# A change to a kernel

A Trainium2 kernel in raw Bass for eight cores. Each change is traced through the code before it is run; then its result is given, and at the end why.

## The inputs

From the reference program:

~~~python
D_MODEL = 1024
BATCH = 1
SEQ = 2048
DEPTH = 1
CONV_WIDTH = D_MODEL
CONV_K = 3
MLA_HEADS = 8
QK_NOPE = 128
QK_ROPE = 64
V_HEAD = 128
Q_LORA = 384
KV_LORA = 256
MLA_WIDTH = MLA_HEADS * V_HEAD
ROPE_THETA = 10000.0
Q_BLOCK = 128
EPS = 1e-6
_SEGMENTS = [CONV_WIDTH, CONV_WIDTH, CONV_WIDTH, CONV_WIDTH,
             Q_LORA, KV_LORA, QK_ROPE, MLA_WIDTH,
             D_MODEL, D_MODEL]
N_IN = int(sum(_SEGMENTS))
SPLIT_POINTS = [int(v) for v in np.cumsum(_SEGMENTS)[:-1]]
kernel_name = "hybrid_conv_mla_gated_merge"
_drawn_inputs = setup_inputs
def setup_inputs(seed: int = 0) -> dict:
    key = jax.random.key(seed)
    ks = jax.random.split(key, 20)
    f32 = jnp.float32
    def w(k, shape, fan_in):
        return jax.random.normal(k, shape, f32) * (fan_in ** -0.5)
    def gain(k, shape):
        return 1.0 + 0.01 * jax.random.normal(k, shape, f32)
    x = jax.random.normal(ks[0], (BATCH, SEQ, D_MODEL), f32)
    c = jax.random.normal(ks[1], (BATCH, D_MODEL), f32)
    positions = jnp.broadcast_to(jnp.arange(SEQ, dtype=jnp.int32)[None, :], (BATCH, SEQ))
    return {
        "x": x,
        "c": c,
        "positions": positions,
        "w_ada": w(ks[2], (DEPTH, D_MODEL, 3 * D_MODEL), D_MODEL) * 0.1,
        "b_ada": 0.01 * jax.random.normal(ks[3], (DEPTH, 3 * D_MODEL), f32),
        "g_pre": gain(ks[4], (DEPTH, D_MODEL)),
        "w_in": w(ks[5], (DEPTH, D_MODEL, N_IN), D_MODEL),
        "conv_w": w(ks[6], (DEPTH, CONV_K, CONV_WIDTH), CONV_K),
        "w_conv_out": w(ks[7], (DEPTH, CONV_WIDTH, D_MODEL), CONV_WIDTH),
        "g_q": gain(ks[8], (DEPTH, Q_LORA)),
        "w_uq": w(ks[9], (DEPTH, Q_LORA, MLA_HEADS * (QK_NOPE + QK_ROPE)), Q_LORA),
        "g_kv": gain(ks[10], (DEPTH, KV_LORA)),
        "w_ukv": w(ks[11], (DEPTH, KV_LORA, MLA_HEADS * (QK_NOPE + V_HEAD)), KV_LORA),
        "w_mla_out": w(ks[12], (DEPTH, MLA_WIDTH, D_MODEL), MLA_WIDTH),
        "w_out": w(ks[13], (DEPTH, D_MODEL, D_MODEL), D_MODEL),
        "g_post": gain(ks[14], (DEPTH, D_MODEL)),
    }
def setup_inputs(seed=0):
    import zlib
    import numpy as np
    out = dict(_drawn_inputs(seed))
    spreads = {}
    factors = {'b_ada': 5.474,
     'g_pre': 8.0,
     'g_q': 22.993,
     'w_uq': 6.15,
     'g_kv': 24.445,
     'w_ukv': 3.416,
     'w_mla_out': 3.444,
     'g_post': 64.0}
    for name, (base, spread) in spreads.items():
        noise = np.random.default_rng([zlib.crc32(name.encode()), seed]).standard_normal(out[name].shape)
        drawn = base * np.exp(spread * noise) if base else spread * noise
        out[name] = __import__('jax').numpy.asarray(drawn.astype(out[name].dtype))
    for name, factor in factors.items():
        out[name] = (out[name] * factor).astype(out[name].dtype)
    return out
~~~

## The kernel

This version passes the check below. Parts that the changes do not touch are left out, as marked.

~~~python
from contextlib import ExitStack
import numpy as np
import concourse.bass as bass
from concourse import mybir
CORES = 8
P = 128
SEQ, D = 2048, 1024
KD = D // P
SB = SEQ // P
RUN = P // CORES
OWN = SB * RUN
TB = OWN // P
# ... lines 13 to 15 left out
EXT = OWN + HALO
EXT_AT = [*range(0, EXT - P, P), EXT - P]
HEADS, NOPE, ROPE, VD = 8, 128, 64, 128
HALF = ROPE // 2
Q_LORA, KV_LORA = 384, 256
KQ, KL = Q_LORA // P, KV_LORA // P
KVW = KV_LORA + ROPE
# ... lines 23 to 26 left out
CH = 512
# ... lines 28 to 44 left out
    for _ in range(n - 1):
# ... lines 46 to 58 left out
UNITS = []
TILES = []
FIRST = 5
# ... lines 62 to 64 left out
GKV_IN, HMASK_IN, INVF_IN = (D, KV_LORA), (D + KV_LORA, HALO), (D + KV_LORA + HALO, HALF)
# ... lines 66 to 69 left out
    at = START_LOADS.index
    when = {(n, k): max(at(("xt", n)), at(("scale", k)) + 1, at(("kw", 2 * k // KD))) for n in range(FIRST) for k in range(KD)}
    return sorted(when, key=lambda p: (when[p], p[0], p[1]))
START_PRODUCTS = start_products()
START_FIRST, START_LAST = {}, {}
for _n, _k in START_PRODUCTS:
# ... lines 76 to 78 left out
W_TILES = []
def _unit(kind, i, tile=None):
    if tile is not None and tile not in W_TILES:
        W_TILES.append(tile)
        TILES.append(tile)
    UNITS.append((kind, i, W_TILES.index(tile) if tile is not None else None))
def _behind(*work):
    EXTRA.setdefault(len(UNITS) - 1, []).append(work)
def _plan():
# ... lines 88 to 94 left out
    for i in range(KD):
        for kind in "vcbz":
# ... lines 97 to 102 left out
            if kind == "z" or (kind == "b" and i % 2):
                TILES.append(("stat", stat))
                stat += 1
        if 1 <= i <= KL + 1:
            _unit("kvb", i - 1)
    for j in range(KD):
        _unit("ga", j, ("w1", w1 + j))
# ... lines 110 to 126 stand in the diff
            _behind("square", 2 * j - 2, 2 * j)
    w1 += KD
    for pair in range(HEADS // 2):
        _unit("q", pair, ("uq", pair))
        if pair == 0:
# ... lines 132 to 138 left out
        if pair in (0, 2):
            _unit("kt", (2 + pair // 2, KL))
    for j in range(KD):
# ... lines 142 to 146 left out
        if j in (1, 2, 4, 5, 7):
            first = {1: 4, 2: 6, 4: 8, 5: 10, 7: 12}[j]
# ... lines 149 to 151 left out
    for j in range(KD):
# ... lines 153 to 155 left out
        if j == 2:
            _behind("high", 3)
            _behind("low", 2)
        if j == 5:
            _behind("low", 3)
        if j in (0, 1, 3, 4):
            _unit("kt", (2 + j // 3, j % 3))
    for first in (0, HEADS // 4):
# ... lines 164 to 169 stand in the diff
TAB_UNITS = range(SB - 5, SB)
W_FINAL = len(W_TILES)
for _t in [("uv", i) for i in range(2)] + [("mo", i) for i in range(KD)] + [("wo", i) for i in range(KD)]:
    W_TILES.append(_t)
    TILES.append(_t)
UNIT_AT = {(kind, i): n for n, (kind, i, _) in enumerate(UNITS)}
# ... lines 176 to 178 left out
for _n, (_, _, _j) in enumerate(UNITS):
    if _j is not None:
        LAST_USE[_j] = _n
N_UNITS = len(UNITS)
# ... lines 183 to 195 left out
for _kind, _i, _ in UNITS:
# ... lines 197 to 203 left out
def latent_columns(i):
    n = ROPE if i == KL else P
    return slice(i * P, i * P + n), slice(i * D, i * D + KD * n), n
F_EARLY = 2
# ... lines 208 to 219 stand in the diff
    GROUPS.append([_keys[i:i + 4] for i in range(0, len(_keys), 4)])
CHUNK_N, BANK_USE = {}, {}
_uses = [0] * 4
for _ch in CHUNKS:
    for _b, _c, _bank, _, _ in _ch:
        CHUNK_N[_b, _c] = len(CHUNK_N)
# ... lines 226 to 230 left out
for _u, _g in enumerate(GROUPS):
    for _i, _keys in enumerate(_g):
        for _b, _, _ in _keys:
# ... lines 234 to 237 left out
for _u, _g in enumerate(GROUPS):
# ... lines 239 to 241 left out
def attention_steps():
    steps = [("scores", -1, i) for i in range(len(CHUNKS[0]))]
    late = []
    for u in range(len(A_UNITS)):
        n_s = len(CHUNKS[u + 1]) if u + 1 < len(A_UNITS) else 0
        done = late
        late = []
        for i in range(max(len(GROUPS[u]) + 1, n_s)):
# ... lines 250 to 253 left out
            if 1 <= i <= len(GROUPS[u]):
                steps.append(("sum", u, i - 1))
                if done:
                    steps.append(("out", u, done.pop(0)))
                late += [b for b, j, _ in GROUPS[u][i - 1] if j == b]
        for b in done:
            steps.append(("out", u, b))
# ... lines 261 to 266 stand in the diff
    if _s[0] == "turn":
        P_LAST[_s[1]] = max(P_LAST.get(_s[1], 0), _n)
def build(nc, xo, xtok, pos, cst, crow, gkv, invf, hmask, wada, xall, xt, w1, kvw, uq, qr, uk, uv, mo, wo, out):
    with ExitStack() as ctx:
        sem = lambda name: ctx.enter_context(nc.semaphore(name))
        sems = lambda name, n: [sem(f"{name}{i}") for i in range(n)]
        psum = ctx.enter_context(nc.psum_tensor("psum", [P, 8, CH], F32))
        base = (nc.sbuf_base + 63) // 64 * 64
        def at(name, kib, shape, dt=F32):
            return nc.alloc_sbuf_tensor_at(name, [P] + list(shape), dt, offset=base + int(kib * 1024))
        ones = at("ones", 0, [P])
        ident = at("ident", 0.5, [P])
# ... lines 279 to 283 left out
        g_col = at("g_col", 1.9375, [KD])
# ... lines 285 to 297 left out
        gg = at("gg", 9.5625, [D])
# ... lines 299 to 304 left out
        R = 13.5625
        raw_a = at("raw", R, [RAW, 1024])
        ol_lo = at("ol_lo", R, [KL, HEADS, OWN], F32R)
# ... lines 308 to 314 left out
        pt_hi = at("pt_hi", R + 16, [3, CH], F32R)
        pt_lo = at("pt_lo", R + 22, [3, CH], F32R)
# ... lines 317 to 330 left out
        ol_hi = at("ol_hi", R, [KL, HEADS, OWN], F32R)
        R += 16
        x_raw = [at(f"x_raw{n}", R + 4 * n, [1024]) for n in range(4)]
        h_hi = at("h_hi", R, [KD, EXT], F32R)
        h_lo = at("h_lo", R + 9, [KD, EXT], F32R)
        kw_lo = at("kw_lo", R + 18, [KD, KVW], F32R)
# ... lines 337 to 360 left out
        kw_hi = at("kw_hi", R + 38, [KD, KVW], F32R)
# ... lines 362 to 367 left out
        y_hi = at("y_hi", R, [KD, OWN], F32R)
        y_lo = at("y_lo", R + 8, [KD, OWN], F32R)
        gate_a = at("gate_a", R + 16, [KD, OWN])
        q_sq = at("q_sq", R + 20, [KQ, OWN])
        pos_i = at("pos_i", R, [TABLE], I32)
        pos_f = at("pos_f", R + 0.125, [TABLE])
        inv_f = at("inv_f", R + 37.75, [HALF])
# ... lines 375 to 381 stand in the diff
        kT_lo = at("kT_lo", R + 16, [KL, SEQ], F32R)
        kn_hi = at("kn_hi", R + 32, [SB, KV_LORA], F32R)
        kn_lo = at("kn_lo", R + 48, [SB, KV_LORA], F32R)
# ... lines 385 to 388 left out
        o_hi = at("o_hi", R + 40, [HEADS, OWN], F32R)
        o_lo = at("o_lo", R + 48, [HEADS, OWN], F32R)
        m_hi = at("m_hi", R + 56, [KD, OWN], F32R)
        m_lo = at("m_lo", R + 64, [KD, OWN], F32R)
# ... lines 393 to 404 left out
        x_in = sems("x_in", FIRST)
# ... lines 406 to 434 left out
        diag_ready = sem("diag_ready")
# ... lines 436 to 438 left out
        whi = sem("whi")
        wlo = sem("wlo")
        wo_used = sem("wo_used")
        kw_hi_r = sem("kw_hi_r")
        kw_lo_r = sem("kw_lo_r")
        p_full = sem("p_full")
# ... lines 445 to 460 left out
        kn_lo_r = sem("kn_lo_r")
# ... lines 462 to 469 left out
        t_free = sems("t_free", 2)
        pt_hi_r = sem("pt_hi_r")
        pv_done = sem("pv_done")
        iv_step = sem("iv_step")
        acc_free = sem("acc_free")
        ol_hi_r = sem("ol_hi_r")
        f_full = sem("f_full")
        f_free = sems("f_free", 8)
        og_hi_r = sem("og_hi_r")
# ... lines 479 to 481 left out
        m_lo_r = sem("m_lo_r")
# ... lines 483 to 491 left out
        def wait_free(eng, n):
            eng.wait_ge(p_free[n % 8], n // 8 + 1)
        def free(ins, n):
            ins.then_inc(p_free[n % 8], 1)
        def unit(*key):
            return UNIT_AT[key]
        def w_split(j):
            if j < W_FINAL:
                slot = (j - FIRST) % RING
                return w_hi[:, slot, :], w_lo[:, slot, :]
            f = j - W_FINAL
            return f_hi[:, f % RING_F, :], f_lo[:, f % RING_F, :]
        def w_buffer_free(eng, j):
# ... lines 505 to 507 left out
            if j < W_FINAL:
                eng.wait_ge(p_full, LAST_USE[j - RING] + 1)
# ... lines 510 to 534 left out
        for n, (kind, i, _) in enumerate(UNITS):
            if kind in ("v", "z", "zz", "kt", "q", "qrt", "qt"):
                ACT_UNITS[n] = len(ACT_UNITS) + 1
        def key_columns(k):
            half = 2 * D
# ... lines 540 to 543 left out
        def _(sp):
# ... lines 545 to 572 left out
            def load_start(t):
# ... lines 574 to 576 left out
                elif kind == "kw":
                    for part in range(KL + 1):
                        _, part_i, width = latent_columns(part)
                        first = part_i.start + i * KD // 2 * width
# ... lines 581 to 638 left out
        def _(pool):
# ... lines 640 to 687 left out
        def _(act):
# ... lines 689 to 739 left out
            def y_high(i):
                act.wait_ge(y_ready, i + 1)
                act.activation(y_hi[:, i, :], y_t[:, i % 2, :], ACT.Copy).then_inc(yhi_r, 1)
            def key_extra(what, first=0, end=0):
# ... lines 744 to 756 left out
                elif what == "high":
                    blocks = slice(4 * first, 4 * first + 4)
                    act.wait_ge(lat_n, 4 * first + 4)
                    act.activation(kn_hi[:, blocks, :], lat[:, blocks, :], ACT.Copy).then_inc(kn_hi_r, 1)
            place = START
            for n, (kind, i, _) in enumerate(UNITS):
# ... lines 763 to 767 left out
                if kind == "qlat":
                    act.wait_ge(p_full, n + 1)
                    act.activation(q_lat[:, i, :], bank(n)[:, 0:OWN], ACT.Copy)
                    free(act.activation(q_sq[:, i, :], bank(n)[:, 0:OWN], ACT.Square), n)
                elif kind == "v":
# ... lines 773 to 775 left out
                    act.wait_ge(p_full, n + 1)
                    if i >= 2:
                        wait_free(act, unit("c", i - 2))
# ... lines 779 to 789 left out
                elif kind in ("z", "zz"):
                    act.wait_ge(p_full, n + 1)
                    if kind == "zz" and i < 2:
                        wait_free(act, unit("z", KD - 2 + i))
                        act.wait_ge(rotated, 2 * TB)
                    elif i >= 2:
                        wait_free(act, unit(kind, i - 2))
# ... lines 797 to 799 left out
                elif kind in ("ga", "gb"):
# ... lines 801 to 805 left out
                    act.wait_ge(p_full, n + 1)
# ... lines 807 to 810 left out
                elif kind == "gg":
                    act.wait_ge(p_full, n + 1)
                    free(act.activation(gg[:, i * CH:(i + 1) * CH], bank(n), ACT.Copy), n)
                elif kind == "kvb":
                    cols, _, width = latent_columns(i)
                    act.wait_ge(p_full, n + 1)
# ... lines 817 to 824 left out
                elif kind == "kt":
# ... lines 826 to 828 left out
                    act.wait_ge(p_full, n + 1)
                    act.activation(dst, bank(n), ACT.Copy).then_inc(u_act, 1)
                elif kind == "q":
                    act.wait_ge(p_full, n + 1)
                    if i == 0:
                        act.wait_ge(wlo, DEEP_LAST - FIRST + 1)
                    act.activation(qd_hi[:, two_heads(i), :], bank(n).rearrange("p (h t) -> p h t", h=2), ACT.Copy).then_inc(u_act, 1)
                elif kind == "qrt":
                    tb, half = i
                    act.wait_ge(p_full, n + 1)
                    act.activation(turned_rows(tb, half), bank(n).rearrange("p (b n) -> p b n", b=8), ACT.Copy).then_inc(u_act, 1)
                elif kind == "qt":
                    pair, a = i
                    act.wait_ge(p_full, n + 1)
# ... lines 843 to 848 left out
            def exponentials(u, first, end):
                for b, c, s_bank, off, w in CHUNKS[u][first:end]:
                    if c == 0:
                        act.wait_ge(nm_ready, b + 1)
                    if off == 0 and u >= 2:
                        act.wait_ge(t_full, P_LAST[u - 2] + 1)
                    act.activation(probs[:, u % 2, off:off + w], psum[:, s_bank, 0:w], ACT.Exp,
                                   bias=neg_max[:, b:b + 1], scale=SCALE,
                                   accum_out=row_sum[:, b, c:c + 1]).then_inc(s_free[s_bank], 1)
            exponentials(0, 0, len(CHUNKS[0]))
            for what, u, i in STEPS:
                if what == "turn":
                    k, g = TURNS[what, u, i], GROUP_N[u, i]
                    w = P * len(GROUPS[u][i])
                    act.wait_ge(t_full, k + 1)
                    if g >= 3:
                        act.wait_ge(pv_done, GROUP_END[g - 3] + 1)
# ... lines 866 to 871 stand in the diff
                    k = TURNS[what, u, i]
                    act.wait_ge(t_full, k + 1)
                    for a in range(KL):
# ... lines 875 to 881 stand in the diff
                act.wait_ge(f_free[h % 4], h // 4 + 1)
                act.activation(o_hi[:, h, :], o_g[:, h, :], ACT.Copy).then_inc(og_hi_r, 1)
            prepare(W_TILES[W_FINAL + 4])
            for n in range(KD):
                prepare(W_TILES[W_FINAL + RING_F + n])
                act.wait_ge(m_ready, n + 1)
                act.activation(m_hi[:, n, :], m_a2[:, n, :], ACT.Copy).then_inc(m_hi_r, 1)
# ... lines 889 to 891 left out
            for tb in range(TB):
                for f in range(2):
# ... lines 894 to 897 left out
                    act.activation(sq_o[:, f, :], psum[:, q, :], ACT.Square, accum_out=o_ss[:, tb, f:f + 1]).then_inc(o_sq_r, 1)
# ... lines 899 to 901 left out
        def _(dve):
            def newton(r, root, mean, step, done):
                dve.reciprocal(r, root).then_inc(step, 1)
                dve.wait_ge(step, done + 1)
                dve.scalar_tensor_tensor(out=root, in0=r, scalar=-0.5, in1=r, op0=ALU.mult, op1=ALU.mult).then_inc(step, 1)
                dve.wait_ge(step, done + 2)
                dve.tensor_tensor(root, root, mean, ALU.mult).then_inc(step, 1)
                dve.wait_ge(step, done + 3)
                dve.scalar_tensor_tensor(out=r, in0=root, scalar=1.5, in1=r, op0=ALU.add, op1=ALU.mult).then_inc(step, 1)
                dve.wait_ge(step, done + 4)
# ... lines 912 to 919 left out
            def prepare(t):
# ... lines 921 to 923 left out
                elif t in W_AT:
# ... lines 925 to 927 left out
                    dve.wait_ge(whi, j - FIRST + 1)
# ... lines 929 to 931 left out
            def tree(half):
                rows = squares[:, half * KD // 2:(half + 1) * KD // 2, :]
                dve.wait_ge(sq_ready, half + 1)
                dve.tensor_tensor(rows[:, 0:2, :], rows[:, 0:2, :], rows[:, 2:4, :], ALU.add).then_inc(sqs_ready, 1)
                dve.wait_ge(sqs_ready, 2 * half + 1)
# ... lines 937 to 940 left out
            def own_root():
                dve.wait_ge(ss_ready, 1)
                dve.tensor_scalar(r_o[:, 0, :], psum[:, R_BANK, 0:len(EXT_AT)], 1.0 / D, EPS, ALU.mult, ALU.add).then_inc(ro_step, 1)
# ... lines 944 to 961 left out
            def key_low(k):
                dve.wait_ge(kw_hi_r, k + 1)
                subtract(dve, kw_lo[:, k, :], kw_s[:, k, :], kw_hi[:, k, :]).then_inc(kw_lo_r, 1)
# ... lines 965 to 981 left out
            def y_low(i):
                dve.wait_ge(yhi_r, i + 1)
                subtract(dve, y_lo[:, i, :], y_t[:, i % 2, :], y_hi[:, i, :]).then_inc(ylo_r, 1)
# ... lines 985 to 1008 left out
            def key_extra(what, first=0, end=0):
                if what == "level":
                    for b in range(first, end):
                        dve.scalar_tensor_tensor(out=lat[:, b, :], in0=lat[:, b, :], scalar=r_tok[:, b:b + 1],
                                                 in1=kv_bias[:, 0:KV_LORA], op0=ALU.mult, op1=ALU.add).then_inc(lat_a, 1)
                elif what == "mean":
                    dve.wait_ge(lat_sq, SB)
                    dve.tensor_scalar(kv_t[:, 0, :], kv_ss[:], 1.0 / KV_LORA, EPS, ALU.mult, ALU.add).then_inc(lt_step, 1)
# ... lines 1017 to 1019 left out
                elif what == "low":
                    blocks = slice(4 * first, 4 * first + 4)
                    dve.wait_ge(kn_hi_r, first + 1)
                    dve.wait_ge(p_full, unit("kt", (first, KL - 1)) + 1)
                    subtract(dve, kn_lo[:, blocks, :], lat[:, blocks, :], kn_hi[:, blocks, :]).then_inc(kn_lo_r, 1)
            place = START
            for n, (kind, i, _) in enumerate(UNITS):
# ... lines 1027 to 1032 left out
                if kind == "v":
# ... lines 1034 to 1048 left out
                    if i >= 2:
                        wait_free(dve, unit("c", i - 2))
                    dve.wait_ge(u_act, ACT_UNITS[n])
                    free(dve.tensor_tensor(v_t[:, i % 2, OWN:EXT], bank(n)[:, OWN:EXT], half_mask[:], ALU.mult), n)
                elif kind == "c":
                    dve.wait_ge(p_full, n + 1)
                    wait_free(dve, unit("v", i))
# ... lines 1056 to 1072 left out
                elif kind == "b":
                    dve.wait_ge(p_full, n + 1)
# ... lines 1075 to 1078 left out
                elif kind == "z":
# ... lines 1080 to 1084 left out
                    wait_free(dve, unit("b", i))
# ... lines 1086 to 1093 left out
                elif kind == "ga" and i == 6:
                    dve.wait_ge(st_root, 1)
                    newton(r_tok[:], st_t[:, 1, :], st_t[:, 0, :], st_step, 1)
                    wait_free(dve, unit("kvb", KL))
                elif kind == "ga" and i == 1:
# ... lines 1099 to 1102 left out
                    dve.tensor_scalar(cos_t[:], cos_t[:], 1.0, None, ALU.add).then_inc(tab_sin, 1)
                    dve.wait_ge(tab_sin, 4)
                    dve.wait_ge(gate_done, KD)
                    dve.tensor_tensor(g_col[:], ada[:, 2 * KD:], consts[:, C_BADA + 2 * KD:C_BADA + 3 * KD],
# ... lines 1107 to 1116 stand in the diff
                    free(dve.tensor_tensor(m_a[:, i, :], x, gate_a[:, i, :], ALU.mult), n)
# ... lines 1118 to 1123 stand in the diff
                    wait_free(dve, n)
                    dve.sem_inc(qs_step, 1)
                elif kind == "kv":
                    if i in TAB_UNITS:
                        first = TAB_UNITS.index(i)
# ... lines 1129 to 1153 left out
                elif kind == "qr":
                    tb, half = i
# ... lines 1156 to 1158 left out
                    dve.wait_ge(p_full, n + 1)
# ... lines 1160 to 1165 left out
                    if half:
                        dve.wait_ge(p_full, unit("qrt", (tb, 0)) + 1)
# ... lines 1168 to 1171 left out
                elif kind == "qrt":
                    tb, half = i
# ... lines 1174 to 1177 left out
                elif kind == "qt":
                    pair, a = i
# ... lines 1180 to 1187 left out
            def row_maximum(u, i):
                b, c, s_bank, _, w = CHUNKS[u][i]
                dve.wait_ge(s_full, CHUNK_N[b, c] + 1)
                dve.tensor_reduce(row_max[:, b, c:c + 1], psum[:, s_bank, 0:w], AX.X, ALU.max).then_inc(mx_step, 1)
# ... lines 1192 to 1202 left out
            def normalise(b):
                for c in range(b // 4 + 1):
                    s_bank, use = BANK_USE[b, c]
                    dve.wait_ge(s_free[s_bank], use + 1)
# ... lines 1207 to 1210 left out
                dve.wait_ge(pv_done, BLOCK_END[b] + 1)
# ... lines 1212 to 1215 left out
            for what, u, i in STEPS:
                if what == "scores":
                    row_maximum(u + 1, i)
                elif what == "turn":
                    k, g = TURNS[what, u, i], GROUP_N[u, i]
                    w = P * len(GROUPS[u][i])
                    dve.wait_ge(pt_hi_r, g + 1)
                    subtract(dve, pt_lo[:, g % 3, 0:w], psum[:, 4 + k % 2, 0:w], pt_hi[:, g % 3, 0:w]).then_inc(t_free[k % 2], 1)
# ... lines 1224 to 1229 left out
                elif what == "out":
                    k = TURNS[what, u, i]
                    dve.wait_ge(ol_hi_r, KL * i + KL)
# ... lines 1233 to 1235 left out
                    ins.then_inc(t_free[k % 2], 1)
            def gated_low(h):
                dve.wait_ge(og_hi_r, h + 1)
                subtract(dve, o_lo[:, h, :], o_g[:, h, :], o_hi[:, h, :]).then_inc(og_lo_r, 1)
            def gated(h):
                dve.wait_ge(f_full, h + 1)
                dve.tensor_tensor(o_g[:, h, :], psum[:, h % 4, 0:OWN], zgate[:, h, :], ALU.mult).then_inc(f_free[h % 4], 1)
# ... lines 1243 to 1250 left out
            def merged_low(n):
                dve.wait_ge(m_hi_r, n + 1)
                subtract(dve, m_lo[:, n, :], m_a2[:, n, :], m_hi[:, n, :]).then_inc(m_lo_r, 1)
            for n in range(KD):
                prepare(W_TILES[W_FINAL + RING_F + n])
                dve.wait_ge(f_full, HEADS + n + 1)
                dve.wait_ge(og_lo_r, HEADS)
                dve.wait_ge(gb_in, 16)
                dve.wait_ge(ma_in, 16)
                dve.tensor_tensor(e_t[:, n, :], psum[:, 4 + n % 4, 0:OWN], gate_b2[:, n, :], ALU.mult).then_inc(f_free[4 + n % 4], 1)
                dve.wait_ge(f_free[4 + n % 4], n // 4 + 1)
# ... lines 1262 to 1268 left out
            for tb in range(TB):
                st = lambda n: o_t[:, tb, n:n + 1]
                def gained(f):
                    half = slice(f * CH, (f + 1) * CH)
                    dve.wait_ge(o_sq_r, 2 * tb + f + 1)
                    dve.tensor_tensor(o_fin[:, tb, half], psum[:, 2 * tb + f, :], gg[:, half], ALU.mult).then_inc(o_gained, 1)
# ... lines 1275 to 1285 left out
                for f in range(2):
                    half = slice(f * CH, (f + 1) * CH)
                    dve.scalar_tensor_tensor(out=o_fin[:, tb, half], in0=o_fin[:, tb, half], scalar=st(2),
# ... lines 1289 to 1298 stand in the diff
                pe.matmul(psum[:, 5 + f, :], ones[0:1, :], rows_in[0:1, f * CH:(f + 1) * CH], start=True, stop=True).then_inc(c_full, 1)
            pe.wait_ge(row_in, 48)
            for a in range(KL):
                first = GKV_IN[0] + a * P
                pe.matmul(psum[:, 7, a:a + 1], rows_in[0:1, first:first + P], ones[0:1, 0:1], start=True, stop=True,
                          skip_group_check=True)
            first = HMASK_IN[0]
# ... lines 1306 to 1314 left out
            def own_roots():
                pe.wait_ge(ro_step, 6)
                for b, first in enumerate(EXT_AT):
                    new = EXT_AT[b - 1] + P - first if b else 0
# ... lines 1319 to 1325 stand in the diff
            for n, k in START_PRODUCTS:
                if k == START_FIRST[n]:
                    pe.wait_ge(x_in[n], 16)
                pe.wait_ge(kw_scaled, k + 1)
                ins = pe.matmul(bank(n)[:, 0:KVW], x_raw[n][:, k * P:(k + 1) * P], kw_s[:, k, :], start=k == START_FIRST[n],
                                stop=k == START_LAST[n])
                if k == START_LAST[n]:
                    ins.then_inc(p_full, 1)
            for n, (kind, i, j) in enumerate(UNITS):
# ... lines 1335 to 1344 left out
                    pe.wait_ge(xr_ready, 2)
                if (kind, i) == ("qlat", 0):
                    pe.wait_ge(hlo_ready, KD)
# ... lines 1348 to 1366 stand in the diff
                        ins = pe.matmul(o[:, 0:OWN], ones[:], q_sq[:, k, :], start=k == 0, stop=k == KQ - 1)
                elif kind == "gg":
                    pe.wait_ge(diag_ready, 3)
                    for k in range(4):
                        ins = pe.matmul(o[:, k * P:(k + 1) * P], ones[:], diag[:, 4 * i + k, :], start=True, stop=True,
                                        skip_group_check=True)
                elif kind == "kvb":
                    _, part_i, width = latent_columns(i)
                    x = kw_raw[:, part_i]
                    pe.wait_ge(bb_ready, 1)
                    for k in range(KD):
                        ins = pe.matmul(o[:, 0:width], b_bc[:, k, :], x[:, k * width:(k + 1) * width], start=k == 0,
# ... lines 1379 to 1385 stand in the diff
                        pe.wait_ge(lat_n, 4 * g + 4)
                    else:
                        pe.wait_ge(key_turned, g + 1)
                    for b in range(4):
                        src = lat[:, 4 * g + b, a * P:(a + 1) * P] if a < KL else k_rope[:, g % 2, b, :]
                        ins = pe.transpose(o[:, b * P:(b + 1) * P], src, ident[:])
# ... lines 1392 to 1397 stand in the diff
                                         (qn_hi[:, k, :], qn_lo[:, k, :]), k == 0, k == KQ - 1)
# ... lines 1399 to 1404 stand in the diff
                elif kind == "qrt":
                    tb, half = i
                    pe.wait_ge(rotated, ROTARY[i] + 1)
                    for h in range(4):
                        ins = pe.transpose(o.rearrange("p (b h r) -> p b h r", h=4, r=RUN)[:, :, h, :], q_rope[tb][:, h, :], ident[:])
# ... lines 1410 to 1423 stand in the diff
                    cols = slice(c * CH, c * CH + w)
                    o = psum[:, s_bank, 0:w]
# ... lines 1426 to 1431 stand in the diff
                    pe.matmul(o, qr_s[:, b].rearrange("p h r -> p (h r)"), kr_lo[:, cols], start=False, stop=False)
                    last = c == b // 4
                    ins = pe.matmul(o, qr_s[:, b].rearrange("p h r -> p (h r)"), kr_hi[:, cols], start=False, stop=not last)
# ... lines 1435 to 1437 left out
                        ins = pe.matmul(o[:, w - P:w], ident_b[:], mask_b[:], start=False, stop=True)
                    ins.then_inc(s_full, 1)
                elif what == "turn":
# ... lines 1441 to 1446 stand in the diff
                            pe.wait_ge(s_free[s_bank], use + 1)
                        ins = pe.transpose(psum[:, 4 + k % 2, m * P:(m + 1) * P], probs[:, u % 2, off:off + P], ident[:])
# ... lines 1449 to 1462 stand in the diff
                    k = TURNS[what, u, i]
                    pe.wait_ge(t_free[k % 2], k // 2)
                    pe.wait_ge(acc_free, i + 1)
                    for a in range(KL):
                        ins = pe.transpose(psum[:, 4 + k % 2, a * P:(a + 1) * P], o_n[:, i % 4, a * P:(a + 1) * P], ident[:])
# ... lines 1468 to 1513 stand in the diff
    import concourse.bacc as _bacc
    from concourse import mybir as _mybir
    from concourse.bass_utils import run_bass_kernel_spmd as _run
# ... lines 1517 to 1559 left out
        at = _np.concatenate([own, _np.maximum(halo, 0)])
# ... lines 1561 to 1580 left out
~~~

## The check

Each version is built for the chip and then run in the instruction-level simulator with its race detector on. The run must end, and the outputs must be finite and agree with the reference within bounds. A version can fail by a data race, a semaphore race, a deadlock, NaN or inf, wrong values, a read of memory that it has not written, or a refusal by the build. The simulator fills memory that was never written with NaN and refuses most reads of bytes that still belong to an earlier tile.

## Change 1, to the kernel above

~~~diff
--- before.py
+++ after.py
@@ -110,17 +110,14 @@
         if stat < SB:
             TILES.append(("stat", stat))
             stat += 1
+        if j in (3, 4, 6, 7):
+            _unit("qrt", (j % 3, j // 6))
         if j in (1, 2, 4, 5):
             _unit("qr", ((j - 1) % 3, j // 4), ("qr", j // 4))
-        if j in (3, 6):
-            for tb in range(TB):
-                _unit("qrt", (tb, j // 6))
     w1 += KD
     for j in range(KD):
         _unit("ya", j, ("w1", w1 + j))
         _behind("level", 2 * j, 2 * j + 2)
-        if j in (5, 6):
-            _unit("gg", j - 5)
         if j in (4, 6):
             _unit("kt", (j // 2 - 2, KL))
         if j >= 1:
@@ -164,6 +161,8 @@
         for a in range(KL):
             for pair in range(first, first + HEADS // 4):
                 _unit("qt", (pair, a), ("uk", pair // 2))
+    for half in range(2):
+        _unit("gg", half)
 _plan()
 M_A_BEHIND, GATE_B_BEHIND = ("w1", KQ + 7 * KD + 1), ("w1", KQ + 6 * KD + 5)
 POS_BEHIND = ("xt", SB - 3)
@@ -208,12 +207,14 @@
 A_UNITS = [[0, 1, 2, 3], [4, 5], [6, 7]] + [[b] for b in range(8, SB)]
 EXP_AHEAD = 2
 CHUNKS, GROUPS = [], []
+_chunks = 0
 for _blocks in A_UNITS:
     _ch, _keys, _off = [], [], 0
     for _b in _blocks:
         for _c in range(_b // 4 + 1):
             _w = min(CH, (_b + 1) * P - _c * CH)
-            _ch.append((_b, _c, len(_ch), _off + _c * CH, _w))
+            _chunks += 1
+            _ch.append((_b, _c, _chunks % 4, _off + _c * CH, _w))
         _keys += [(_b, j, _off + j * P) for j in range(_b + 1)]
         _off += (_b + 1) * P
     CHUNKS.append(_ch)
@@ -261,6 +262,14 @@
         steps.append(("softmax", u, 0))
     return steps + [("out", len(A_UNITS), b) for b in late]
 STEPS = attention_steps()
+EARLY_EXP, EARLY_EXP_TO = {}, {}
+for _u in range(len(A_UNITS) - 1):
+    if len(A_UNITS[_u + 1]) > 1:
+        _blocks = [[n for n, c in enumerate(CHUNKS[_u + 1]) if c[0] == b] for b in A_UNITS[_u + 1][:-1]]
+        for _n in _blocks:
+            if _n[-1] + 1 < len(GROUPS[_u]):
+                EARLY_EXP[_u, _n[-1] + 1] = (_n[0], _n[-1] + 1)
+                EARLY_EXP_TO[_u + 1] = _n[-1] + 1
 TURNS = {s[0:1] + s[1:]: n for n, s in enumerate(x for x in STEPS if x[0] in ("turn", "out"))}
 P_LAST = {}
 for _s, _n in TURNS.items():
@@ -375,7 +384,7 @@
         ang = at("ang", R + 0.25, [TABLE, HALF])
         turns = at("turns", R + 2.5, [TABLE, HALF])
         s_half = at("s_half", R + 35, [TABLE, HALF])
-        diag = at("diag", R + 28, [KD, P])
+        diag = at("diag", R - 6, [KD, P])
         b_bc = at("b_bc", R + 74, [KD, P])
         iota_f = at("iota_f", R + 78, [P])
         kT_hi = at("kT_hi", R, [KL, SEQ], F32R)
@@ -866,6 +875,8 @@
                     act.activation(pt_hi[:, g % 3, 0:w], psum[:, 4 + k % 2, 0:w], ACT.Copy).then_inc(pt_hi_r, 1)
                     if len(A_UNITS[u]) == 1:
                         exponentials(u, i + EXP_AHEAD, i + EXP_AHEAD + 1)
+                    if EARLY_EXP.get((u, i)):
+                        exponentials(u + 1, *EARLY_EXP[u, i])
                     if u == len(A_UNITS) - 1 and 1 <= i <= F_EARLY:
                         prepare(W_TILES[W_FINAL + i - 1])
                 elif what == "out":
@@ -875,7 +886,7 @@
                         act.activation(out_columns(ol_hi, a, i), turned_out(k, a), ACT.Copy,
                                        scale=k_gain[:, a:a + 1]).then_inc(ol_hi_r, 1)
                 elif what == "softmax" and u + 1 < len(A_UNITS):
-                    exponentials(u + 1, 0, EXP_AHEAD if len(A_UNITS[u + 1]) == 1 else len(CHUNKS[u + 1]))
+                    exponentials(u + 1, EARLY_EXP_TO.get(u + 1, 0), EXP_AHEAD if len(A_UNITS[u + 1]) == 1 else len(CHUNKS[u + 1]))
             for f in range(F_EARLY, 4):
                 prepare(W_TILES[W_FINAL + f])
             for h in range(HEADS):
@@ -1107,10 +1118,6 @@
                                       ALU.add).then_inc(diag_ready, 1)
                     dve.wait_ge(diag_ready, 1)
                     dve.tensor_tensor(g_col[:], g_col[:], consts[:, C_GPOST:C_GPOST + KD], ALU.mult).then_inc(diag_ready, 1)
-                    dve.wait_ge(diag_ready, 2)
-                    for k in range(KD):
-                        ins = dve.tensor_scalar(diag[:, k, :], ident[:], g_col[:, k:k + 1], None, ALU.mult)
-                    ins.then_inc(diag_ready, 1)
                 elif kind == "ya":
                     dve.wait_ge(p_full, n + 1)
                     wait_free(dve, unit("ga", i))
@@ -1118,6 +1125,12 @@
                 elif kind == "zz":
                     dve.wait_ge(u_act, ACT_UNITS[n])
                     free(dve.tensor_tensor(zgate[:, i, :], x, sg_t[:, i % 2, :], ALU.mult), n)
+                    if i == KD - 2:
+                        dve.wait_ge(p_full, unit("kt", (SB // 4 - 1, KL)) + 1)
+                        dve.wait_ge(diag_ready, 2)
+                        for k in range(KD):
+                            ins = dve.tensor_scalar(diag[:, k, :], ident[:], g_col[:, k:k + 1], None, ALU.mult)
+                        ins.then_inc(diag_ready, 1)
                 elif kind == "qss":
                     dve.wait_ge(p_full, n + 1)
                     free(dve.tensor_scalar(r_q[:, 0, :], x, 1.0 / Q_LORA, EPS, ALU.mult, ALU.add), n)
@@ -1289,10 +1302,14 @@
                                              in1=x_own[:, tb, half], op0=ALU.mult, op1=ALU.add).then_inc(o_done, 1)
         @blk.tensor
         def _(pe):
+            def highs(out_, a, b, start):
+                pe.matmul(out_, a[0], b[1], start=start, stop=False)
+                pe.matmul(out_, a[0], b[0], start=False, stop=False)
+            def low(out_, a, b, stop):
+                return pe.matmul(out_, a[1], b[0], start=False, stop=stop)
             def passes(out_, a, b, start, stop):
-                pe.matmul(out_, a[0], b[1], start=start, stop=False)
-                pe.matmul(out_, a[1], b[0], start=False, stop=False)
-                return pe.matmul(out_, a[0], b[0], start=False, stop=stop)
+                highs(out_, a, b, start)
+                return low(out_, a, b, stop)
             pe.wait_ge(ready, 6)
             pe.wait_ge(crow_in, 16)
             for f in range(2):
@@ -1319,7 +1336,9 @@
                     ins = pe.matmul(psum[:, R_BANK, R_AT + first + new:R_AT + first + P], ones[:], r_diag[:, b, new:], start=True,
                                     stop=True, skip_group_check=True)
                 ins.then_inc(rb_ready, 1)
-            def split_ready(j):
+            def high_ready(j):
+                pe.wait_ge(whi, j - FIRST + 1)
+            def low_ready(j):
                 pe.wait_ge(wlo, j - FIRST + 1)
             def columns(pair, k, n=P):
                 return tuple(x[:, k * n:(k + 1) * n] for x in pair)
@@ -1348,19 +1367,24 @@
                 if n >= 8:
                     wait_free(pe, n - 8)
                 if j is not None:
-                    split_ready(j)
+                    high_ready(j)
                     w = w_split(j)
                 o = bank(n)
                 if kind in ("qlat", "v", "c", "b", "z", "ga", "zz", "gb"):
                     width = EXT if kind in "vc" else OWN
                     for k in range(KD):
-                        ins = passes(o[:, 0:width], columns(w, k), (h_hi[:, k, 0:width], h_lo[:, k, 0:width]),
-                                     k == 0, k == KD - 1)
+                        highs(o[:, 0:width], columns(w, k), (h_hi[:, k, 0:width], h_lo[:, k, 0:width]), k == 0)
+                    low_ready(j)
+                    for k in range(KD):
+                        ins = low(o[:, 0:width], columns(w, k), (h_hi[:, k, 0:width], h_lo[:, k, 0:width]), k == KD - 1)
                 elif kind == "ya":
                     for k in range(KD):
                         if i == 0:
                             pe.wait_ge(ylo_r, k + 1)
-                        ins = passes(o[:, 0:OWN], columns(w, k), (y_hi[:, k, :], y_lo[:, k, :]), k == 0, k == KD - 1)
+                        highs(o[:, 0:OWN], columns(w, k), (y_hi[:, k, :], y_lo[:, k, :]), k == 0)
+                    low_ready(j)
+                    for k in range(KD):
+                        ins = low(o[:, 0:OWN], columns(w, k), (y_hi[:, k, :], y_lo[:, k, :]), k == KD - 1)
                 elif kind == "qss":
                     for k in range(KQ):
                         wait_free(pe, unit("qlat", k))
@@ -1379,7 +1403,10 @@
                                         stop=k == KD - 1)
                 elif kind == "kv":
                     for k in range(KD):
-                        ins = passes(o[:, 0:KVW], columns(w, k), (kw_hi[:, k, :], kw_lo[:, k, :]), k == 0, k == KD - 1)
+                        highs(o[:, 0:KVW], columns(w, k), (kw_hi[:, k, :], kw_lo[:, k, :]), k == 0)
+                    low_ready(j)
+                    for k in range(KD):
+                        ins = low(o[:, 0:KVW], columns(w, k), (kw_hi[:, k, :], kw_lo[:, k, :]), k == KD - 1)
                 elif kind == "kt":
                     g, a = i
                     if a < KL:
@@ -1392,6 +1419,7 @@
                 elif kind == "q":
                     if i == 0:
                         pe.wait_ge(qn_lo_r, KQ)
+                    low_ready(j)
                     for half in range(2):
                         for k in range(KQ):
                             ins = passes(o[:, half * OWN:(half + 1) * OWN], columns(w, KQ * half + k),
@@ -1399,6 +1427,7 @@
                 elif kind == "qr":
                     tb, _ = i
                     toks = slice(tb * P, (tb + 1) * P)
+                    low_ready(j)
                     for k in range(KQ):
                         ins = passes(o[:, 0:OWN], (qn_hi[:, k, toks], qn_lo[:, k, toks]), columns(w, k, 256), k == 0,
                                      k == KQ - 1)
@@ -1410,14 +1439,17 @@
                 elif kind == "qt":
                     pair, a = i
                     wait_free(pe, unit("q", pair))
+                    low_ready(j)
                     for half in range(2):
                         h = 2 * pair + half
                         ins = passes(o.rearrange("p (b h r) -> p b h r", h=2, r=RUN)[:, :, half, :], columns(w, KL * (h % 4) + a),
                                      (qd_hi[:, h, :], qd_lo[:, h, :]), True, True)
                 ins.then_inc(p_full, 1)
-            for n in range(N_UNITS - 8, N_UNITS):
-                wait_free(pe, n)
-            pe.wait_ge(kn_lo_r, SB // 4)
+            for pair in range(HEADS // 2):
+                for a in range(KL):
+                    wait_free(pe, unit("qt", (pair, a)))
+            def first_use(b):
+                wait_free(pe, N_UNITS - 1 - (N_UNITS - 1 - b) % 8)
             for what, u, i in STEPS:
                 if what == "scores":
                     b, c, s_bank, _, w = CHUNKS[u + 1][i]
@@ -1426,6 +1458,8 @@
                     use = BANK_USE[b, c][1]
                     if use >= 1:
                         pe.wait_ge(s_free[s_bank], use)
+                    else:
+                        first_use(s_bank)
                     for a in range(KL):
                         passes(o, (qt_hi[:, a, b].rearrange("p h r -> p (h r)"), qt_lo[:, a, b].rearrange("p h r -> p (h r)")),
                                (kT_hi[:, a, cols], kT_lo[:, a, cols]), a == 0, False)
@@ -1441,6 +1475,8 @@
                     k = TURNS[what, u, i]
                     if k >= 2:
                         pe.wait_ge(t_free[k % 2], k // 2)
+                    else:
+                        first_use(4 + k)
                     for m, (b, key, off) in enumerate(GROUPS[u][i]):
                         s_bank, use = BANK_USE[b, key // 4]
                         if m == 0 or key % 4 == 0:
@@ -1449,14 +1485,21 @@
                     ins.then_inc(t_full, 1)
                 elif what == "sum":
                     k, g = TURNS["turn", u, i], GROUP_N[u, i]
-                    pe.wait_ge(t_free[k % 2], k // 2 + 1)
                     keys = GROUPS[u][i]
+                    def turned(m):
+                        return tuple(x[:, g % 3, m * P:(m + 1) * P] for x in (pt_hi, pt_lo))
+                    pe.wait_ge(pt_hi_r, g + 1)
                     for m, (b, key, _) in enumerate(keys):
                         if key == 0 and b >= 2:
                             pe.wait_ge(acc_free, b - 1)
-                        ins = passes(psum[:, 6 + b % 2, 0:KV_LORA],
-                                     (pt_hi[:, g % 3, m * P:(m + 1) * P], pt_lo[:, g % 3, m * P:(m + 1) * P]),
-                                     (kn_hi[:, key, :], kn_lo[:, key, :]), key == 0, key == b)
+                        if key == 0 and b < 2:
+                            first_use(6 + b)
+                        if b == key and b % 4 == 0:
+                            pe.wait_ge(kn_lo_r, b // 4 + 1)
+                        highs(psum[:, 6 + b % 2, 0:KV_LORA], turned(m), (kn_hi[:, key, :], kn_lo[:, key, :]), key == 0)
+                    pe.wait_ge(t_free[k % 2], k // 2 + 1)
+                    for m, (b, key, _) in enumerate(keys):
+                        ins = low(psum[:, 6 + b % 2, 0:KV_LORA], turned(m), (kn_hi[:, key, :], kn_lo[:, key, :]), key == b)
                         if m + 1 == len(keys) or keys[m + 1][0] != b:
                             ins.then_inc(pv_done, 1)
                 elif what == "out":
@@ -1468,46 +1511,82 @@
                     ins.then_inc(t_full, 1)
             for s in range(4):
                 pe.wait_ge(s_free[s], SCORE_USES[s])
+            pe.wait_ge(ol_hi_r, KL * SB)
+            for h in range(HEADS // 2):
+                j = W_FINAL
+                low_ready(j)
+                for a in range(KL):
+                    w = columns(w_split(j), KL * h + a)
+                    pe.matmul(psum[:, h, 0:OWN], w[1], ol_hi[:, a, h, :], start=a == 0, stop=False)
+                    pe.matmul(psum[:, h, 0:OWN], w[0], ol_hi[:, a, h, :], start=False, stop=False)
             for s in range(2):
                 pe.wait_ge(t_free[s], (len(TURNS) + 1 - s) // 2)
             pe.wait_ge(acc_free, SB)
-            for h in range(HEADS):
-                j = W_FINAL + h // 4
-                split_ready(j)
-                if h >= 4:
-                    pe.wait_ge(f_free[h % 4], h // 4)
+            for h in range(HEADS // 2):
+                for a in range(KL):
+                    w = columns(w_split(W_FINAL), KL * h + a)
+                    ins = pe.matmul(psum[:, h, 0:OWN], w[0], ol_lo[:, a, h, :], start=False, stop=a == KL - 1)
+                ins.then_inc(f_full, 1)
+            for h in range(HEADS // 2, HEADS):
+                j = W_FINAL + 1
+                low_ready(j)
+                pe.wait_ge(f_free[h % 4], h // 4)
                 for a in range(KL):
                     ins = passes(psum[:, h % 4, 0:OWN], columns(w_split(j), KL * (h % 4) + a),
                                  (ol_hi[:, a, h, :], ol_lo[:, a, h, :]), a == 0, a == KL - 1)
                 ins.then_inc(f_full, 1)
             for n in range(KD):
                 j = W_FINAL + 2 + n
-                split_ready(j)
+                high_ready(j)
                 if n >= 4:
                     pe.wait_ge(f_free[4 + n % 4], n // 4)
-                for k in range(HEADS):
-                    if n == 0:
+                o = psum[:, 4 + n % 4, 0:OWN]
+                if n == 0:
+                    low_ready(j)
+                    for k in range(HEADS):
+                        w = columns(w_split(j), k)
+                        pe.wait_ge(og_hi_r, k + 1)
+                        pe.matmul(o, w[1], o_hi[:, k, :], start=k == 0, stop=False)
+                        pe.matmul(o, w[0], o_hi[:, k, :], start=False, stop=False)
+                    for k in range(HEADS):
                         pe.wait_ge(og_lo_r, k + 1)
-                    ins = passes(psum[:, 4 + n % 4, 0:OWN], columns(w_split(j), k), (o_hi[:, k, :], o_lo[:, k, :]),
-                                 k == 0, k == HEADS - 1)
+                        ins = pe.matmul(o, columns(w_split(j), k)[0], o_lo[:, k, :], start=False, stop=k == HEADS - 1)
+                else:
+                    for k in range(HEADS):
+                        highs(o, columns(w_split(j), k), (o_hi[:, k, :], o_lo[:, k, :]), k == 0)
+                    low_ready(j)
+                    for k in range(HEADS):
+                        ins = low(o, columns(w_split(j), k), (o_hi[:, k, :], o_lo[:, k, :]), k == HEADS - 1)
                 ins.then_inc(f_full, 1)
             for s in range(4):
                 pe.wait_ge(f_free[s], 2)
             late = KD - 3
-            steps = [(k, tb, f) for k in range(late) for tb in range(TB) for f in range(2)]
-            steps += [(k, tb, f) for tb in range(TB - 1) for k in range(late, KD) for f in range(2)]
+            def last_rows(k, tb):
+                return tuple(x[:, k, tb * P:(tb + 1) * P] for x in (m_hi, m_lo))
+            for k in range(late):
+                j = W_FINAL + 2 + KD + k
+                high_ready(j)
+                pe.wait_ge(m_lo_r, k + 1)
+                for tb in range(TB):
+                    for f in range(2):
+                        m, w = last_rows(k, tb), columns(w_split(j), f, CH)
+                        pe.matmul(psum[:, 2 * tb + f, :], m[1], w[0], start=k == 0, stop=False)
+                        pe.matmul(psum[:, 2 * tb + f, :], m[0], w[0], start=False, stop=False)
+                low_ready(j)
+                for tb in range(TB):
+                    for f in range(2):
+                        ins = pe.matmul(psum[:, 2 * tb + f, :], last_rows(k, tb)[0], columns(w_split(j), f, CH)[1], start=False,
+                                        stop=False)
+                ins.then_inc(wo_used, 1)
+            steps = [(k, tb, f) for tb in range(TB - 1) for k in range(late, KD) for f in range(2)]
             steps += [(k, TB - 1, f) for f in range(2) for k in range(late, KD)]
             for k, tb, f in steps:
                 j = W_FINAL + 2 + KD + k
-                split_ready(j)
+                low_ready(j)
                 pe.wait_ge(m_lo_r, k + 1)
-                toks = slice(tb * P, (tb + 1) * P)
-                ins = passes(psum[:, 2 * tb + f, :], (m_hi[:, k, toks], m_lo[:, k, toks]), columns(w_split(j), f, CH),
-                             k == 0, k == KD - 1)
+                ins = passes(psum[:, 2 * tb + f, :], last_rows(k, tb), columns(w_split(j), f, CH), False, k == KD - 1)
                 if k == KD - 1:
                     ins.then_inc(o_full, 1)
-                if k < late and (tb, f) == (TB - 1, 1):
-                    ins.then_inc(wo_used, 1)
 def kernel(x, c, positions, w_ada, b_ada, g_pre, w_in, conv_w, w_conv_out, g_q, w_uq, g_kv, w_ukv,
            w_mla_out, w_out, g_post):
     import numpy as _np
~~~

### Trace

1. The diff in order.
- `_plan`: `qrt` units move to j = 3, 4, 6, 7, and the two `gg` units go to the end of `UNITS`.
- `CHUNKS`: score banks rotate as `_chunks % 4` in place of `len(_ch)`.
- `EARLY_EXP`, `EARLY_EXP_TO`: new tables. ACT runs some exponentials of unit u+1 after turns of unit u.
- `diag`: moves from R + 28 to R - 6. Its writes move from DVE's `ga` 1 to DVE's `zz` 6, and `diag_ready` still ends at 3.
- `passes` is split into `highs` and `low`. `split_ready` becomes `high_ready` on `whi` and `low_ready` on `wlo`.
- The wait for the last 8 units becomes waits on the `qt` units plus `first_use(b)` per bank. The `kn_lo_r` wait moves into "sum".
- "sum": all `highs` of a group first, then all `low`, with `pv_done` raised in the second loop.
- Tail: the `uv`, `mo` and `wo` products are reordered by which half is ready.

2. `qrt` order. TB is 256 / 128 = 2. By hand: j=1 gives qr (0,0), j=2 qr (1,0), j=3 qrt (0,0), j=4 qrt (1,0) then qr (0,1), j=5 qr (1,1), j=6 qrt (0,1), j=7 qrt (1,1). Does a second-half `qr` wait on a later unit? DVE has `dve.wait_ge(p_full, unit("qrt", (tb, 0)) + 1)`. Units qrt (0,0) and (1,0) both stand before qr (0,1), so that wait looks backward and closes.

3. `gg` and `diag`. `gg` waits `diag_ready` 3. The first two increments come at `ga` 1 and the third at `zz` 6. DVE first waits for `kt` (3, KL), placed at pair 2 of the q loop. That loop's printed end precedes both following KD loops, and `gg` comes after everything. No cycle is visible. Which buffers lie in R - 6 to R - 2 is in left-out lines; the wait covers the last transpose out of `k_rope`, and nothing printed contradicts the choice.

4. Weight halves. `highs` reads only `a[0]`, hence `w_hi` under `whi`. `low` reads `a[1]`, hence `w_lo` under `wlo`. In `v`, `ya` and `kv` units `low_ready(j)` stands between the loops. `q`, `qr` and `qt` call `low_ready(j)` before `passes`. For "kv", start is at k = 0 in `highs` and stop at k = 7 in `low`, one group in one bank. These close.

5. `first_use`. `N_UNITS - 1 - (N_UNITS - 1 - b) % 8` is the last unit congruent to b modulo 8, and `wait_free` asks `n // 8 + 1` of `p_free[n % 8]`. Each attention bank is thus released by its last projection user. Score banks use `s_bank`, turns 4 + k, accumulators 6 + b. This closes as well.

6. Score banks. Unit 0 has blocks 0 to 3, one chunk each, so banks are 1, 2, 3, 0. Unit 1 has blocks 4 and 5, two chunks each, banks 1, 2, 3, 0 again. Block 8 has three, banks 1, 2, 3, and block 9 starts at 0. `BANK_USE` is filled from the same tuple, so `s_free` counts follow the bank.

7. "sum", by hand. For unit 0, `_keys` runs (0,0), (1,0), (1,1), (2,0), (2,1), (2,2), (3,0) and so on, ten entries. `GROUPS.append([_keys[i:i + 4] for i in range(0, len(_keys), 4)])` cuts it without regard to block. Group 0 is therefore (0,0), (1,0), (1,1), (2,0): three blocks in one group.

8. PE at step ("sum", 0, 0). After `pt_hi_r` reaches 1, the first loop runs:
- m=0, block 0, key 0: `first_use(6)`, `kn_lo_r` ≥ 1, `highs` into bank 6.
- m=1, block 1, key 0: `first_use(7)`, `highs` into bank 7.
- m=2, block 1, key 1: `highs` into bank 7.
- m=3, block 2, key 0: `if key == 0 and b >= 2: pe.wait_ge(acc_free, b - 1)`, that is `acc_free` ≥ 1, since block 2 reuses bank 6.

9. Can `acc_free` be 1 there? Block i's output step waits `acc_free, i + 1` before reading `o_n`, and the tail waits `acc_free, SB`. So it counts blocks whose accumulator has been taken out, and the first count belongs to block 0. The DVE's `normalise` holds `dve.wait_ge(pv_done, BLOCK_END[b] + 1)`. `BLOCK_END`'s assignment is left out, but it must be at least 0 for a wait on block 0 to mean anything, so `pv_done` ≥ 1 is needed.

10. Who raises `pv_done`? Only `ins.then_inc(pv_done, 1)` in the second loop, after `low`. That loop starts once the first loop has ended, and the first loop is held at m=3. At that point `pv_done` is 0, because this is the first "sum" step of all. In the old code `passes` and the increment shared one loop: m=0 gave `pv_done` 1 and m=2 gave 2 before the wait at m=3.

11. Could anything let PE past? PE's own later instructions cannot run ahead of a wait: the Trainium skill's tensor-engine page allows only a weight load to be pulled ahead of matmuls in flight, and matmuls start in program order. Nor can DVE evacuate block 0 early, as its wait on `pv_done` stands in front. PE waits for `acc_free`, DVE for `pv_done`, and PE owns `pv_done`. The cycle closes on every schedule.

12. Remaining places. `EARLY_EXP[0, 2] = (0, 2)` fires after turn 2 of unit 0, later than the first sum, so it is not reached. In the tail, heads 0 to 3 issue `w[1]` and `w[0]` against `ol_hi` after `ol_hi_r` 32, then `ol_lo` after `acc_free` 16 and the `t_free` waits, which is consistent. `mo` n=0 waits `og_hi_r` and then `og_lo_r` in order. The new instructions are matmuls of existing forms into PSUM, with no new operand kind.

13. Weighing. The only unresolved item is the placement of `diag`, a possible overlap with no printed evidence. The cycle at ("sum", 0, 0) is certain, and comes from moving `pv_done` behind a wait that depends on it. The forecast is a hang at the first attention sum: PE stuck on `acc_free` ≥ 1, DVE on `pv_done` ≥ 1.

Verdict before the run: it deadlocks (chance of passing: 3 in 100).

### Result

The version deadlocked.

~~~text
DeadlockException: Deadlock detected!
simulate(): machine quiescent with 45 timeline(s) still parked — deadlock:
  core 0 I-1320: parked on SemWait { wait: SyncWait { sync_type: semaphore, id: 208, ant_name: Some("t_full"), wait_mode: sem_ge_imm, wait_value: Some(3), wait_reg: None }, receive_overhead_ns: 8 }
  core 0 I-2430: parked on SemWait { wait: SyncWait { sync_type: semaphore, id: 212, ant_name: Some("pv_done"), wait_mode: sem_ge_imm, wait_value: Some(1), wait_reg: None }, receive_overhead_ns: 7 }
  core 0 I-449: parked on SemWait { wait: SyncWait { sync_type: semaphore, id: 201, ant_name: Some("s_full"), wait_mode: sem_ge_imm, wait_value: Some(40), wait_reg: None }, receive_overhead_ns: 0 }
[cut]
~~~

## Trying a fix

Steps 7 to 11 found this fault. `pv_done` ≥ 1 is DVE's wait for block 0; `t_full` ≥ 3 is ACT's for turn 2, behind PE's first sum. The owner of `s_full` ≥ 40, the total chunk count, is not printed, and the list is cut. A repair must issue the pending `low` products before the `acc_free` wait.

~~~diff
--- before.py
+++ after.py
@@ -1489,7 +1489,18 @@
                     def turned(m):
                         return tuple(x[:, g % 3, m * P:(m + 1) * P] for x in (pt_hi, pt_lo))
+                    def lows(first, end):
+                        pe.wait_ge(t_free[k % 2], k // 2 + 1)
+                        for m in range(first, end):
+                            b, key, _ = keys[m]
+                            ins = low(psum[:, 6 + b % 2, 0:KV_LORA], turned(m), (kn_hi[:, key, :], kn_lo[:, key, :]), key == b)
+                            if m + 1 == len(keys) or keys[m + 1][0] != b:
+                                ins.then_inc(pv_done, 1)
+                    done = 0
                     pe.wait_ge(pt_hi_r, g + 1)
                     for m, (b, key, _) in enumerate(keys):
                         if key == 0 and b >= 2:
+                            if keys[done][0] <= b - 2:
+                                lows(done, m)
+                                done = m
                             pe.wait_ge(acc_free, b - 1)
                         if key == 0 and b < 2:
@@ -1498,9 +1509,5 @@
                             pe.wait_ge(kn_lo_r, b // 4 + 1)
                         highs(psum[:, 6 + b % 2, 0:KV_LORA], turned(m), (kn_hi[:, key, :], kn_lo[:, key, :]), key == 0)
-                    pe.wait_ge(t_free[k % 2], k // 2 + 1)
-                    for m, (b, key, _) in enumerate(keys):
-                        ins = low(psum[:, 6 + b % 2, 0:KV_LORA], turned(m), (kn_hi[:, key, :], kn_lo[:, key, :]), key == b)
-                        if m + 1 == len(keys) or keys[m + 1][0] != b:
-                            ins.then_inc(pv_done, 1)
+                    lows(done, len(keys))
                 elif what == "out":
                     k = TURNS[what, u, i]
~~~

At group 0 the low products of blocks 0 and 1 now run before the wait for block 2, raising `pv_done` to 2, so DVE can release bank 6. No other group holds blocks two apart, so the rest keep the new order, and the count and order of `pv_done` increments are unchanged. The wait on `t_free` depends only on turn 0. The remaining risk is what the hang hid: the moved `diag`, whose neighbours are not printed, and the reordered tail. Chance of passing: 82 in 100.

The patched version passed the check.

The run confirms that the version with `lows` ends with no hang, race or value outside the bounds, `diag` and the tail included; it was not run on a chip. The patch cures the fault. It gives up the highs-first order at group 0 only, where block 2's first products now also wait for `t_free`. No other printed place needs mending. Giving `t_full` ≥ 3 to ACT's turn 2 rests partly on left-out lines and is likely.

## Why change 1 failed

The rule comes from the code: a wait cannot stand, on the same queue, before the increment that it depends on. Before the change, `passes` and the increment shared one loop, so blocks 0 and 1 had been counted when block 2 asked for its bank. The Trainium skill's page on debugging hangs names unsatisfiable semaphore waits as a cause, so a chip would hang too (not run).

The trace in hindsight. The forecast was right. Steps 7 to 11 decided it, and they hold. Recounted and agreeing: ten keys, banks 1, 2, 3, 0, the old counts 1 at m=0 and 2 at m=2, `ol_hi_r` 32, `acc_free` 16. Step 9 rested on left-out lines for the `acc_free` increment and for the place of DVE's wait in the order of steps; the parked wait and the passing repair, which changes the "sum" branch alone, support it. PE's own wait on `acc_free` is not among the printed messages. Step 12's order of turn 2 after the first sum also rested on left-out step lines, and the message fits it. Step 3's doubt over `diag` is settled for the simulator only: the patched version leaves that placement as it was.

To carry over. When a loop of matmuls is split so that completion increments move to a second loop, check each wait left in the first loop for one that needs those increments, above all where one group spans several blocks sharing accumulator banks.
